# A change to a kernel

A Trainium2 kernel in Tile. Each change is traced through the code before it is run; then its result is given, and at the end why.

## The inputs

From the reference program:

~~~python
D_MODEL = 1024
BATCH = 1
SEQ = 2048
DEPTH = 1
D_MIX = D_MODEL
DN_WIDTH = D_MIX // 2
DN_HEADS = 4
DN_HEAD_DIM = DN_WIDTH // DN_HEADS
CONV_K = 4
DN_CHUNK = 64
SGU_WIDTH = D_MIX - DN_WIDTH
SGU_GROUPS = 4
SGU_GROUP_DIM = SGU_WIDTH // SGU_GROUPS
SGU_CHUNK = 128
IN_COLS = 4 * DN_WIDTH + 2 * DN_HEADS + 2 * SGU_WIDTH
MOE_GROUPS = 8
EXPERTS_PER_GROUP = 8
N_EXPERTS = MOE_GROUPS * EXPERTS_PER_GROUP
TOP_K = 2
D_EXPERT = D_MODEL // 2
MOE_BLOCK = 128
DEEPNORM_ALPHA = (2.0 * DEPTH) ** 0.25
DEEPNORM_BETA = (8.0 * DEPTH) ** -0.25
LN_EPS = 1e-5
RMS_EPS = 1e-6
kernel_name = "hybrid_deltanet_sgu_hmoe_deepnorm"
_first_inputs = setup_inputs
_narrow_inputs = setup_inputs
~~~

The reference program's inputs, by name, type and shape:

~~~text
x: float32 [1, 2048, 1024]
w_in: float32 [1, 1024, 3080]
conv_w: float32 [1, 4, 1536]
a_log: float32 [1, 4]
dt_bias: float32 [1, 4]
dn_norm_w: float32 [1, 128]
sgu_ln_g: float32 [1, 512]
sgu_ln_b: float32 [1, 512]
w_spatial: float32 [1, 4, 128, 128]
b_spatial: float32 [1, 4, 128]
w_out: float32 [1, 1024, 1024]
ln1_g: float32 [1, 1024]
ln1_b: float32 [1, 1024]
w_router_group: float32 [1, 1024, 8]
b_router_group: float32 [1, 8]
w_router_expert: float32 [1, 1024, 64]
b_router_expert: float32 [1, 64]
w_gate: float32 [1, 64, 1024, 512]
w_up: float32 [1, 64, 1024, 512]
w_down: float32 [1, 64, 512, 1024]
ln2_g: float32 [1, 1024]
ln2_b: float32 [1, 1024]
~~~

## The kernel

This version passes the check below. Parts that the changes do not touch are left out, as marked.

~~~python
from contextlib import ExitStack
import numpy as np
import concourse.bass as bass
import concourse.tile as tile
from concourse import mybir
from concourse.masks import make_identity
F32 = mybir.dt.float32
FR = mybir.dt.float32r
BF = mybir.dt.bfloat16
I32 = mybir.dt.int32
U32 = mybir.dt.uint32
AF = mybir.ActivationFunctionType
OP = mybir.AluOpType
AX = mybir.AxisListType
PSUM = bass.MemoryType.PSUM
P = 128
D = 1024
S = 2048
NT = S // P
CH = 512
NCH = S // CH
TPC = CH // P
H = 4
KD = D // P
NE = 64
DE = 512
# ... lines 27 to 29 left out
NF, NPER, PLACES = 4, 5, "ppppBbppmmmmm"
PER = len(PLACES)
PAIR, MID = PLACES.count("p"), PLACES.count("m")
LAST = NPER * (1 + MID)
UNITS = NF + NPER * PER
RING = 12, 14
# ... lines 36 to 38 left out
    at = [z for z in range(PER) if z == 0 or PLACES[z] != PLACES[z - 1]]
# ... lines 40 to 47 left out
def bc(ap, shape):
    return ap.to_broadcast(shape)
# ... lines 50 to 52 left out
class Threads:
# ... lines 54 to 56 left out
    def add(self, gen, prio, delay=0):
        s = [prio, self.t + delay, gen, True]
        self.side.append(s)
# ... lines 60 to 92 left out
class K:
    def __init__(self, tc, ins, out, scr):
        self.tc, self.nc, self.i, self.out, self.scr = tc, tc.nc, ins, out, scr
    def split(self, hi, lo, src, engine=None):
        nc = self.nc
        nc.scalar.activation(hi, src, AF.Copy)
# ... lines 99 to 104 left out
    def consts(self, pool):
        nc = self.nc
        self.ident = pool.tile([P, P], F32, name="ident")
        make_identity(nc, self.ident)
        self.half = pool.tile([P, 16], F32, name="half")
        nc.vector.memset(self.half, -0.5)
    def rpow(self, out, in_, w):
        self.nc.gpsimd.tensor_tensor(out, in_, self.half[:, :w], OP.pow)
    def mixer(self, base, keep, moe_load):
        tc, nc, I = self.tc, self.nc, self.i
        ident = self.ident
        hb = [P, H, P]
        CB = 16
        NB = P // CB
        W = TPC * H
        sh = [P, TPC, H]
# ... lines 121 to 123 left out
        def pool(ctx, name, bufs, side, space=None):
            kw = {"space": space} if space is not None else {}
            return ctx.enter_context(tc.tile_pool(name=name, bufs=bufs, side=side, reuse_waits="tile", **kw))
        fp = pool(right, "m_f", 4, "right")
        tp = pool(right, "m_t", 2, "right")
        sp = pool(right, "m_s", 2, "right")
        psall = ExitStack()
        psb = pool(psall, "m_pb", 4, "left", PSUM)
        psd = pool(psall, "m_pd", 4, "left", PSUM)
        cp = pool(left, "m_c", 1, "left")
        xp = pool(left, "m_x", 4, "left")
        wp = pool(left, "m_w", 2, "left")
        bp = pool(left, "m_b", 2, "left")
# ... lines 137 to 140 left out
        def mask(m):
            return bc(m.unsqueeze(1), hb)
        def rows(v):
            return bc(v.unsqueeze(2), hb)
        class Feed:
# ... lines 146 to 150 left out
            def load(f):
                while f.next_load < len(f.src) and f.next_load < f.next_split + f.depth:
# ... lines 153 to 156 left out
                    f.raw.append(rv)
                    f.next_load += 1
            def split(f):
                ap, n, width, dst = f.src[f.next_split]
                if dst is None:
                    hi = f.wp.tile([P, f.width], FR, tag="hi", bufs=f.parts, name="whi")[:, :n * width].rearrange("p (k n) -> p k n", k=n)
                    lo = f.wp.tile([P, f.width], FR, tag="lo", bufs=f.parts, name="wlo")[:, :n * width].rearrange("p (k n) -> p k n", k=n)
                else:
                    hi, lo = dst()
                f.load()
                self.split(hi, lo, f.raw.pop(0))
                f.out.append((hi, lo))
                f.next_split += 1
                f.load()
            def get(f):
                f.next_get += 1
                while f.next_split < min(f.limit, f.next_get + f.ahead):
                    f.split()
                return f.out.pop(0)
        GV = [(0, 4), (4, 4)]
        ORDER = list(range(16, 20)) + list(range(16))
        PART = [5, 15]
        for j in range(2):
            ORDER.insert(ORDER.index(PART[j]), 20 + j)
        def xtile():
            return (xp.tile([P, 2, CH], FR, tag="xh", name="xh"), xp.tile([P, 2, CH], FR, tag="xl", name="xl"))
        def pieces(c):
            xq = [(I["xT"][c, :, 2 * q:2 * q + 2, :], 2, CH, xtile) for q in range(4)]
            wv = [(I["w_v"][0, :, k:k + n, :], n, 260, None) for k, n in GV]
            pcs = [xq[0], wv[0], xq[1], xq[2], wv[1], xq[3]]
            pcs += [(I["w_v"][1, :, k:k + n, :], n, 260, None) for k, n in GV]
            for m in ORDER:
                pcs.append((I["w_out"][:, 2 * c + m - 20:2 * c + m - 19, :], 1, D, None) if m >= 20 else (I["w_q"][m], KD, P, None))
            return pcs
        def part_out(o, j):
            hi, lo = o.feed.get()
            nc.sync.dma_start(self.scr["w"][0][:, 2 * o.c + j, :], hi[:, 0, :].bitcast(F32))
            nc.sync.dma_start(self.scr["w"][1][:, 2 * o.c + j, :], lo[:, 0, :].bitcast(F32))
        feed = Feed(wp, [p for c in range(NCH) for p in pieces(c)], 3)
        feed.load()
        feed.split()
        feed.split()
        ones = cp.tile([P, P], F32, name="ones")
        nc.vector.memset(ones, 1.0)
        tri = cp.tile([P, P], F32, name="tri")
        nc.gpsimd.affine_select(tri, ones, pattern=[[1, P]], compare_op=OP.is_ge, fill=0.0,
                                base=0, channel_multiplier=-1)
        gts = cp.tile([P, P], F32, name="gts")
        nc.gpsimd.affine_select(gts, ones, pattern=[[-1, P]], compare_op=OP.is_gt, fill=0.0,
                                base=0, channel_multiplier=1)
        convw = cp.tile([P, 12, 4], F32, name="convw")
        nc.sync.dma_start(convw, I["conv_w"])
        alog = cp.tile([P, H], F32, name="alog")
        nc.sync.dma_start(alog, I["a_log"].partition_broadcast(P))
        dtb = cp.tile([P, H], F32, name="dtb")
        nc.sync.dma_start(dtb, I["dt_b"].partition_broadcast(P))
        sgg = cp.tile([P, H], F32, name="sgg")
        nc.sync.dma_start(sgg, I["sgu_g"])
        sgb = cp.tile([P, H], F32, name="sgb")
        nc.sync.dma_start(sgb, I["sgu_b"])
        dnw = cp.tile([P, 1], F32, name="dnw")
        nc.sync.dma_start(dnw, I["dn_w"])
        wsT = cp.tile(hb, F32, name="wsT")
        nc.sync.dma_start(wsT, I["w_sp"])
        cst = cp.tile(hb, F32, name="cst")
        nc.sync.dma_start(cst.rearrange("p g t -> p (g t)"), I["b_sp"].partition_broadcast(P))
        fill = bp.tile([P, CH + 3], I32, tag="pj", name="fill")[:, :CH]
        blk = {P: ones}
# ... lines 225 to 230 stand in the diff
        def setup():
            nc.gpsimd.affine_select(wsT, wsT, pattern=[[0, H], [1, P]], compare_op=OP.is_ge, fill=0.0,
                                    base=0, channel_multiplier=-1)
            nc.gpsimd.memset(fill, SENT)
            nc.vector.memset(carry, 0.0)
            nc.vector.memset(St[0], 0.0)
            nc.vector.memset(hpos, 0.5)
            for b in (16, 32, 64):
                t = cp.tile([P, P], F32, name=f"blk{b}")
                tv = t.rearrange("p (a c) -> p a c", c=b)
                nc.gpsimd.affine_select(tv, ones.rearrange("p (a c) -> p a c", c=b),
                                        pattern=[[-b, P // b], [0, b]], compare_op=OP.is_ge,
                                        fill=0.0, base=0, channel_multiplier=1)
# ... lines 244 to 249 stand in the diff
                nc.vector.tensor_tensor(t, t, gts, OP.mult)
                bm[b] = t
                for z in range(2):
                    hf[b, z] = cp.tile([P, 1], F32, name=f"hf{b}_{z}")
                nc.vector.tensor_reduce(hf[b, 1], t, AX.X, OP.max)
                nc.vector.tensor_scalar(hf[b, 0], hf[b, 1], -1.0, 1.0, op0=OP.mult, op1=OP.add)
            nc.gpsimd.affine_select(id16, bc(ones[:, 0:1].unsqueeze(2), [P, CB, CB]), pattern=[[1, CB], [-1, CB]],
                                    compare_op=OP.is_equal, fill=0.0, base=0, channel_multiplier=0)
            nc.scalar.activation(alog, alog, AF.Exp)
        def setup_cst():
            pr = psd.tile([P, 512], F32, tag="dn", name="prs")
            nc.tensor.matmul(pr, ones, wsT.rearrange("p g t -> p (g t)"), start=True, stop=True)
            for g in range(H):
                nc.vector.scalar_tensor_tensor(cst[:, g, :], pr[:, g * P:(g + 1) * P], sgb[:, g:g + 1], cst[:, g, :],
                                               OP.mult, OP.add)
        prefills = []
        tv = self.scr["tab"].rearrange("(p r) c -> p (r c)", p=P)
        for z in range(2):
            prefills.append((tv[:, z * 2048:(z + 1) * 2048], bc(fill.unsqueeze(1), [P, 4, 512])))
        def four(lhsT, rhs, name):
            p = psd.tile(hb, F32, tag="dn", name=name)
            for h in range(H):
                nc.tensor.matmul(p[:, h, :], lhsT(h), rhs(h), start=True, stop=True)
            return p
        def tfour(src, name):
            p = psd.tile(hb, F32, tag="dn", name=name)
            for h in range(H):
                nc.tensor.transpose(p[:, h, :], src(h), ident)
            return p
        def sumsq(pt, out4):
            sq = tp.tile(hb, F32, tag="ta", bufs=5, name="sq")
            nc.scalar.activation(sq, pt, AF.Square)
            nc.vector.tensor_reduce(out4, sq, AX.X, OP.add)
        class O:
            pass
        def xsl(t, k, s):
            return t[k // 2][:, k % 2, s]
        def xpiece(o, q):
            while len(o.xh) <= q:
                h, l = o.feed.get()
                o.xh.append(h), o.xl.append(l)
        def tokmajor(o, width, fin):
            ps = [psb.tile([P, 512], F32, tag="big", name="pz") for _ in range(TPC)]
            for k in range(KD):
                xpiece(o, k // 2)
                if k % 4 == 0:
                    hi, lo = o.feed.get()
                for t in range(TPC):
                    ts = slice(t * P, (t + 1) * P)
                    self.mm3(ps[t][:, :width], xsl(o.xh, k, ts), xsl(o.xl, k, ts), hi[:, k % 4, :], lo[:, k % 4, :],
                             k == 0, k == KD - 1)
                    yield 3 * width * 0.42
            for t in range(TPC):
                fin(t, ps[t])
        def chmajor(o, m, fin, last=False):
            if m in PART:
                part_out(o, PART.index(m))
            hi, lo = o.feed.get()
            if o.late is not None:
                o.late()
                o.late = None
            ps = psb.tile([P, 512], F32, tag="big", name="pm")
            for k in range(KD):
                self.mm3(ps, hi[:, k, :], lo[:, k, :], xsl(o.xh, k, slice(0, CH)), xsl(o.xl, k, slice(0, CH)),
                         k == 0, k == KD - 1)
                yield 650
                if last and k in (2, 3, 5) and o.feed.next_split < len(o.feed.src):
                    o.feed.split()
            fin(ps)
        def conv(o, m, out):
            def fin(ps):
                pj = bp.tile([P, CH + 3], F32, tag="pj", name="pj")
                nc.gpsimd.tensor_copy(pj[:, :3], carry[:, m, :])
                nc.scalar.activation(pj[:, 3:], ps, AF.Copy)
                nc.scalar.activation(out, ps, AF.Copy, scale=convw[:, m, 3:4])
# ... lines 325 to 335 left out
        def main_a(o, prev, side, done):
            if prev is not None:
                done(prev.vp)
            o.ba = sp.tile([P, TPC, 8], F32, tag="ba", name="ba", bufs=1)
            o.vg = [bp.tile([P, 512], F32, tag="kv", name="vg", bufs=5) for _ in range(TPC)]
# ... lines 341 to 354 left out
            o.uT = bp.tile([P, H, CH], F32, tag="G", name="uT", bufs=1)
# ... lines 356 to 360 left out
        def main_b(o, prev, side, done):
# ... lines 362 to 364 left out
            for h in range(H):
# ... lines 366 to 368 left out
                ks.append(bp.tile([P, CH], F32, tag="kv", name="kT", bufs=5))
# ... lines 370 to 373 left out
            for h in range(H):
# ... lines 375 to 377 left out
                v = bp.tile([P, CH], F32, tag="kv", name="vT", bufs=5)
                vs.append(v)
# ... lines 380 to 382 left out
            o.qT = [fp.tile([P, CH], F32, tag="qT", name="qT") for _ in range(H)]
# ... lines 384 to 389 left out
            o.zT = fp.tile([P, H, CH], F32, tag="zT", name="zT", bufs=1)
# ... lines 391 to 398 left out
        def gate_norm(o):
            o.mv, o.rs = [], []
            for t in range(TPC):
                mv = sp.tile([P, H, 2], F32, tag="mv", bufs=4, name="mv")
                for g in range(H):
                    st = sp.tile([P, 6], F32, tag="st", name="st")
                    nc.vector.bn_stats(st, o.vg[t][:, g * P:(g + 1) * P])
                    nc.vector.bn_aggr(mv[:, g, :], st)
                rs = sp.tile([P, H], F32, tag="rs", bufs=4, name="rs")
                nc.vector.tensor_scalar(rs, mv[:, :, 1], LN_EPS, None, op0=OP.add)
                self.rpow(rs, rs, H)
                o.mv.append(mv), o.rs.append(rs)
                yield 0, 500
            for t in range(TPC):
                for g in range(H):
                    gs = slice(g * P, (g + 1) * P)
# ... lines 415 to 417 left out
        def gating(o):
            for t in range(TPC):
                pm = four(lambda g: o.vg[t][:, g * P:(g + 1) * P], lambda g: wsT[:, g, :], "pmx")
                yt = tp.tile(hb, F32, tag="ta", bufs=5, name="yts")
# ... lines 422 to 425 left out
                nc.sync.dma_start(self.scr["yT"][o.c, :, 4:8, t * P:(t + 1) * P], yt)
        def gates(o):
            ba = o.ba
            g3 = sp.tile(sh, F32, tag="g3", name="g3", bufs=1)
            ab = sp.tile(sh, F32, tag="gab", name="gab", bufs=1)
            mx = sp.tile(sh, F32, tag="gmx", name="gmx", bufs=1)
            be = sp.tile(sh, F32, tag="be", name="be", bufs=1)
            bsq = o.bsq = sp.tile(sh, F32, tag="bsq", name="bsq", bufs=1)
            nc.vector.tensor_tensor(g3, ba[:, :, 4:8], bc(dtb.unsqueeze(1), sh), OP.add)
# ... lines 435 to 440 left out
            nc.vector.scalar_tensor_tensor(g3, ab, -1.0, bc(alog.unsqueeze(1), sh), OP.mult, OP.mult)
# ... lines 442 to 446 left out
            pg = psd.tile([P, 512], F32, tag="dn", name="pg")
            nc.tensor.matmul(pg[:, 0:16], tri, gf, start=True, stop=True)
            nc.tensor.matmul(pg[:, 16:32], gts, gf, start=True, stop=True)
            nc.tensor.matmul(pg[:, 32:48], ones, gf, start=True, stop=True)
            o.eg = sp.tile([P, 3, TPC, H], F32, tag="eg", name="eg")
# ... lines 452 to 454 left out
            for t in range(TPC):
                gm = tp.tile(hb, F32, tag="ta", bufs=5, name="gm")
                nc.vector.tensor_tensor(gm, mask(tri), rows(g3[:, t, :]), OP.mult)
                gms.append(gm)
            yield 500, 6500
            for t in range(TPC):
                yield from scanned(o, t)
                pd = psd.tile([P, 512], F32, tag="dn", name="pd")
                nc.tensor.matmul(pd, gts, gms[t].rearrange("p h i -> p (h i)"), start=True, stop=True)
                d = fp.tile(hb, F32, tag="dec", name="dec")
                nc.scalar.activation(d.rearrange("p h i -> p (h i)"), pd, AF.Exp)
                nc.gpsimd.affine_select(d, d, pattern=[[0, H], [1, P]], compare_op=OP.is_ge, fill=0.0,
                                        base=0, channel_multiplier=-1)
                o.dec.append(d)
                yield 860, 0
        def blocks(d):
            return d.rearrange("w b r s -> (b r) w s")
        def scanned(o, t):
            while o.prev is not None and o.prev.tiles <= t:
                yield 0, 500
        def after(s):
            while s[3]:
                yield 0, 500
        def ktrans(o, ks):
            o.kt = [fp.tile(hb, F32, tag="kt", name="kt") for _ in range(TPC)]
            rk = o.rk = sp.tile(sh, F32, tag="rk", name="rk", bufs=1)
            for t in range(TPC):
                yield from scanned(o, t)
                pt = tfour(lambda h: ks[h][:, t * P:(t + 1) * P], "ptk")
                nc.scalar.activation(o.kt[t], pt, AF.Copy)
                sumsq(pt, rk[:, t, :])
                yield 440, 5000
        def kprep(o):
            o.ktT = []
            G = o.G = bp.tile([P, TPC, H, P], F32, tag="G", name="G", bufs=1)
            Gc = sp.tile([P, W, CB], F32, tag="Gc", name="Gc", bufs=1)
            rk = o.rk
            rkf = rk.rearrange("p t h -> p (t h)")
            nc.vector.tensor_scalar(rkf, rkf, RMS_EPS, None, op0=OP.add)
            self.rpow(rkf, rkf, W)
            yield 0, 4000
            nc.vector.tensor_tensor(rkf, rkf, o.bsq.rearrange("p t h -> p (t h)"), OP.mult)
            for t in range(TPC):
                nc.vector.tensor_tensor(o.kt[t], o.kt[t], rows(rk[:, t, :]), OP.mult)
                if t % 2:
                    yield 0, 1500
            for t in range(TPC):
                p2 = tfour(lambda h: o.kt[t][:, h, :], "p2")
                kT = fp.tile(hb, F32, tag="ktT", name="ktT")
                nc.scalar.activation(kT, p2, AF.Copy)
                o.ktT.append(kT)
                yield 440, 500 if t < 3 else 0
            for t in range(TPC):
                kT = o.ktT[t]
                pk = four(lambda h: kT[:, h, :], lambda h: kT[:, h, :], "pk")
                nc.scalar.activation(G[:, t], pk, AF.Copy)
                gd = tp.tile(hb, F32, tag="ta", bufs=5, name="gd")
                nc.gpsimd.tensor_tensor(gd, G[:, t], mask(blk[CB]), OP.mult)
                nc.vector.tensor_reduce(Gc[:, t * H:(t + 1) * H, :], gd.rearrange("p h (b s) -> p h s b", s=CB), AX.X, OP.add)
                yield 870, 500 if t < 3 else 3000
            nc.sync.dma_start(blocks(self.scr["blk"][0]), Gc)
            yield 0, 3500
            L = sp.tile([P, CB, CB], F32, tag="L", name="L", bufs=1)
            nc.sync.dma_start(L, self.scr["blk"][0].rearrange("w b r s -> (w b) r s"))
            o.L = L
        def merge(o):
            yield 0, 5000
            Tt = sp.tile([P, CB, CB], F32, tag="Tt", name="Tt", bufs=1)
            nc.vector.tensor_copy(Tt, id16)
            pr = sp.tile([P, CB, CB], F32, tag="pr", name="pr", bufs=1)
            for i in range(1, CB):
                nc.vector.tensor_tensor(pr[:, :i, :i], Tt[:, :i, :i], bc(o.L[:, i:i + 1, :i], [P, i, i]), OP.mult)
                nc.vector.tensor_reduce(Tt[:, :i, i], pr[:, :i, :i], AX.X, OP.add, negate=True)
                yield 0, 1000
            Ti = sp.tile([P, CB, CB], F32, tag="L", name="Ti", bufs=1)
            nc.vector.tensor_copy(Ti, Tt.rearrange("p c i -> p i c"))
            XYc = []
            yield 0, 1000
# ... lines 533 to 585 stand in the diff
            for i in range(9 + TPC):
                for t in range(TPC):
                    if 0 <= i - t < 9:
                        pe = next(st[t])
                        yield pe, (0, 500, 0, 0)[t]
        def vprep(o, vs):
            o.vb = []
            for t in range(TPC):
                pt = tfour(lambda h: vs[h][:, t * P:(t + 1) * P], "ptv")
                v = fp.tile(hb, F32, tag="vb", name="vb")
                nc.vector.tensor_tensor(v, pt, rows(o.bsq[:, t, :]), OP.mult)
                o.vb.append(v)
                yield 440, 500
        def qprep(o):
            o.rq = rq = sp.tile([P, TPC, H], F32, tag="rq", name="rq")
            for t in range(TPC):
                pt = tfour(lambda h: o.qT[h][:, t * P:(t + 1) * P], "ptq")
                sumsq(pt, rq[:, t, :])
                yield 440, 500
            rqf = rq.rearrange("p t h -> p (t h)")
            nc.vector.tensor_scalar(rqf, rqf, RMS_EPS, float(P), op0=OP.add, op1=OP.mult)
            self.rpow(rqf, rqf, W)
            o.rq2 = sp.tile([P, TPC, H], F32, tag="rq2", name="rq2")
            nc.vector.tensor_tensor(o.rq2, rq, rq, OP.mult)
        def attn(o):
            o.at = []
            for t in range(TPC):
                tsl = slice(t * P, (t + 1) * P)
                pa = four(lambda h: o.ktT[t][:, h, :], lambda h: o.qT[h][:, tsl], "pa")
                nc.vector.tensor_tensor(o.dec[t], pa, o.dec[t], OP.mult)
                o.at.append(o.dec[t])
                yield 870, 0
        def scan(o):
            o.outs = []
            def out(t, y, ro):
                nc.vector.tensor_tensor(ro, ro, o.rq[:, t, :], OP.mult)
                nc.vector.tensor_tensor(y, y, rows(ro), OP.mult)
                yield 0, 8000
                py = tfour(lambda h: y[:, h, :], "pyt")
                yt = tp.tile(hb, F32, tag="ta", bufs=5, name="ytd")
                nc.vector.tensor_tensor(yt, py, o.zT[:, :, t * P:(t + 1) * P], OP.mult)
                yield 440, 5000
                nc.sync.dma_start(self.scr["yT"][o.c, :, 0:4, t * P:(t + 1) * P], yt)
            for t in range(TPC):
                tsl = slice(t * P, (t + 1) * P)
                S0, S1 = St[t % 2], St[(t + 1) % 2]
                pp = four(lambda h: o.ktT[t][:, h, :], lambda h: S0[:, h, :], "pp")
                R = tp.tile(hb, F32, tag="R", bufs=1, name="R")
                nc.vector.tensor_tensor(R, pp, rows(o.eg[:, 0, t, :]), OP.mult)
                nc.vector.tensor_tensor(R, o.vb[t], R, OP.subtract)
                po = four(lambda h: o.qT[h][:, tsl], lambda h: S0[:, h, :], "po")
                nc.gpsimd.tensor_tensor(o.kt[t], o.kt[t], rows(o.eg[:, 1, t, :]), OP.mult)
                yield 1740, 1500
                y = tp.tile(hb, F32, tag="o", name="o")
                nc.vector.tensor_tensor(y, po, rows(o.eg[:, 0, t, :]), OP.mult)
                pv = four(lambda h: o.T[t][:, h, :], lambda h: R[:, h, :], "pv")
                V = tp.tile(hb, F32, tag="V", bufs=1, name="V")
                nc.scalar.activation(V, pv, AF.Copy)
                yield 870, 3500
                pS = four(lambda h: o.kt[t][:, h, :], lambda h: V[:, h, :], "pS")
                for h in range(H):
                    nc.vector.scalar_tensor_tensor(S1[:, h, :], S0[:, h, :], o.eg[:, 2, t, h:h + 1], pS[:, h, :],
                                                   OP.mult, OP.add)
                p4 = four(lambda h: o.at[t][:, h, :], lambda h: V[:, h, :], "p4")
                o.tiles = t + 1
                nc.vector.tensor_tensor(y, y, p4, OP.add)
                ro = sp.tile([P, H], F32, tag="ro", name="ro")
# ... lines 653 to 656 left out
                o.outs.append(run.add(out(t, y, ro), 1, 5500))
# ... lines 658 to 673 left out
        cp2 = pool(base, "o_c", 1, "left")
        yp = pool(base, "o_y", 4, "left")
        wp2 = pool(base, "o_w", 2, "left")
        bp2 = pool(base, "o_b", 2, "left")
        sp2 = pool(base, "o_s", 1, "left")
# ... lines 679 to 689 left out
        nc.gpsimd.iota(io64, pattern=[[1, NE]], base=0, channel_multiplier=0, allow_small_or_imprecise_dtypes=True)
        rec = cp2.tile([P, NT, 2, 4], I32, name="rec")
        nc.gpsimd.iota(rec[:, :, :, 0], pattern=[[P, NT], [0, 2]], base=0, channel_multiplier=1)
        nc.gpsimd.iota(rec[:, :, :, 2], pattern=[[2 * P, NT], [1, 2]], base=0, channel_multiplier=2)
# ... lines 694 to 698 left out
        nc.gpsimd.affine_select(lts, onesb, pattern=[[1, P]], compare_op=OP.is_gt, fill=0.0,
                                base=0, channel_multiplier=-1)
# ... lines 701 to 710 left out
        for c, t0, nt in units:
            kp = 1024 // (nt * P)
            pcs += [(self.scr["yT"][c, :, k:k + kp, t0 * P:(t0 + nt) * P], kp, nt * P, ytile(kp, nt * P)) for k in range(0, KD, kp)]
        feed = Feed(wp2, pcs, 0, ahead=0, width=1024)
        wq, kept = [], {}
        def wload():
# ... lines 717 to 720 left out
            for j in range(2):
                nc.sync.dma_start(q[j].bitcast(F32), self.scr["w"][j][:, k:k + 2, z * 512:(z + 1) * 512])
            if u == KEPT:
                kept[z, k] = q
            wq.append(q)
# ... lines 726 to 733 left out
        loads = [lambda i=i, k=k: keep["ring"][i].append(self.load1(i, k)) for i, k in list(in_use(NF))[:NR]]
        def main_c(o, side):
# ... lines 736 to 739 left out
            def residual(t):
                rows_of.append((o, t))
# ... lines 742 to 745 left out
                o.xr.append(bp2.tile([P, D], F32, tag="xr", bufs=NXR, name="xr"))
                nc.sync.dma_start(o.xr[t], I["x"][tt * P:(tt + 1) * P, :])
            for z in range(2):
                ps = [psb.tile([P, 512], F32, tag="big", name="po2") for _ in range(nt)]
                for k in range(KD):
                    if z == 0 and k % kp == 0:
                        yy.append(feed.get())
# ... lines 753 to 769 left out
                zz = slice(z * 512, (z + 1) * 512)
# ... lines 771 to 773 left out
            bc = side(logits(o), 2, 13000)
            o.rt = side(chain(after(bc), *([after(o.before.rt)] if o.before is not None else []), route(o)), 3)
        def norm(o):
# ... lines 777 to 784 left out
            if o.last:
                for t, xr in enumerate(o.xr):
# ... lines 787 to 802 left out
        def logits(o):
            c, t0, nt = o.unit
            t0 += c * TPC
            o.pl = psd.tile([P, TPC, 72], F32, tag="dn", name="pl")
            for t, xr in enumerate(o.xr):
# ... lines 808 to 810 left out
                for z in range(2):
                    pt = tfour(lambda k: xr[:, (4 * z + k) * P:(4 * z + k + 1) * P], "pt")
                    nc.scalar.activation(hT[:, 4 * z:4 * z + 4, :], pt, AF.Copy)
                yield 880, 2500
                (nc.scalar if o.last else nc.sync).dma_start(self.scr["h"][(t0 + t) * P:(t0 + t + 1) * P, :], xr)
# ... lines 816 to 819 left out
        def route(o):
            c, t0, nt = o.unit
            lg = sp2.tile([P, TPC, 72], F32, tag="lg", name="lg")[:, :nt]
            nc.vector.tensor_tensor(lg, o.pl[:, :nt], bc(br.unsqueeze(1), [P, nt, 72]), OP.add)
            yield from self.route(c * TPC + t0, lg, sp2, psd, io64, rec, onesb, lts, eacc, scat)
        prev.sc = run.add(chain(attn(prev), scan(prev)), 0)
        before = None
# ... lines 827 to 831 left out
        for u, unit in enumerate(units):
# ... lines 833 to 850 left out
        self.plan(keep, cp2, psd, plan, onesb, eacc)
        psall.close()
    def plan_consts(self, keep, cp):
        nc = self.nc
        per = [P, NPER, PER]
        c = {}
        def iota(name, shape, pattern, base, mult, sl=None, dt=F32):
            if name not in c:
                c[name] = cp.tile(shape, dt, name="p" + name)
            nc.gpsimd.iota(c[name] if sl is None else c[name][:, :, sl], pattern=pattern, base=base,
                           channel_multiplier=mult, allow_small_or_imprecise_dtypes=True)
        for a, b in places():
            kind, nth = PLACES[a], PLACES[:a].count(PLACES[a])
            if kind in "pm":
                n, first = (PAIR, LAST) if kind == "p" else (MID, NPER)
                iota("rank", per, [[n, NPER], [1, b - a]], first + nth, 0, slice(a, b))
            else:
                iota("rank", per, [[1, NPER], [0, 1]], 0, 0, slice(a, b))
        iota("base", per, [[0, NPER], [0, PER]], 0, NE)
        z = PLACES.index("b")
        iota("base", per, [[0, NPER], [0, 1]], P * NE, NE, slice(z, z + 1))
        nc.gpsimd.iota(keep["rows"][:, :NF], pattern=[[1, NF]], base=0, channel_multiplier=NE)
# ... lines 873 to 878 left out
    def plan(self, keep, cp, psd, c, onesb, eacc):
        nc = self.nc
        LB = UNITS - NF
        pc = psd.tile([P, NE], F32, tag="dn", name="pc")
        nc.tensor.matmul(pc, onesb, eacc, start=True, stop=True)
        pcc = psd.tile([NE, 1], F32, tag="dn", name="pcc")
# ... lines 885 to 888 left out
        more = cp.tile([NE, NE], BF, name="more")
        nc.vector.tensor_scalar(more, key[:NE], kc, None, op0=OP.is_lt)
        prc = psd.tile([NE, 1], F32, tag="dn", name="prc")
        nc.tensor.matmul(prc, more, onesb[:NE, 0:1], start=True, stop=True)
        prr = psd.tile([P, NE], F32, tag="dn", name="prr")
# ... lines 894 to 898 left out
        pp = psd.tile([P, LB], F32, tag="dn", name="pperm")
# ... lines 900 to 902 left out
        nc.vector.tensor_tensor(rows, pp.rearrange("p (a b) -> p a b", b=PER), c["base"], OP.add)
# ... lines 904 to 909 left out
        nc.vector.tensor_scalar(t, prr, float(NPER), float(P), op0=OP.is_lt, op1=OP.mult)
        nc.vector.tensor_scalar(cap, prr, float(LAST), -float(h), op0=OP.is_ge, op1=OP.mult)
        nc.vector.tensor_tensor(cap, cap, t, OP.add)
        nc.vector.memset(cap[:, :NF], 0.0)
        nc.vector.tensor_scalar(cap, cap, float(P), None, op0=OP.add)
# ... lines 915 to 919 left out
        nc.vector.tensor_reduce(n, ov, AX.X, OP.add)
        nc.vector.tensor_copy(keep["n"], n)
    def route(self, t0, lg, sp, psd, io64, rec, onesb, lts, eacc, scat):
        tc, nc = self.tc, self.nc
        T = lg.shape[1]
        def s3(n, tag, dt=F32):
            return sp.tile([P, TPC, n], dt, tag=tag, name=tag)[:, :T]
        gm, gi = s3(8, "gm"), s3(8, "gi", U32)
        for t in range(T):
# ... lines 929 to 934 left out
        nc.vector.tensor_tensor(oh, bc(io64[:, 0:8].unsqueeze(1), [P, T, 8]), bc(gf, [P, T, 8]), OP.is_equal)
        ex = s3(8, "ex")
        nc.vector.tensor_tensor(ex, lg[:, :, 0:8], bc(gm[:, :, 0:1], [P, T, 8]), OP.subtract)
# ... lines 938 to 940 left out
        for t in range(T):
            nc.vector.tensor_tensor(wm[:, t, :].rearrange("p (g e) -> p g e", g=8),
                                    lg[:, t, 8:72].rearrange("p (g e) -> p g e", g=8),
                                    bc(oh[:, t, :].unsqueeze(2), [P, 8, 8]), OP.mult)
        yield 0, 0
        wi = s3(8, "wi")
        nc.vector.tensor_reduce(wi, wm.rearrange("p t (g e) -> p t e g", g=8), AX.X, OP.add)
        em, ei = s3(8, "em"), s3(8, "ei", U32)
        for t in range(T):
# ... lines 950 to 954 left out
        nc.vector.scalar_tensor_tensor(ee, bc(gf, [P, T, 2]), 8.0, ee, OP.mult, OP.add)
# ... lines 956 to 959 left out
        E = sp.tile([P, TPC, 2, NE], F32, tag="E", name="E")[:, :T]
        EB = s3(64, "EB", BF)
        for t in range(T):
            nc.vector.tensor_tensor(E[:, t], bc(io64.unsqueeze(1), [P, 2, NE]), bc(ee[:, t, :].unsqueeze(2), [P, 2, NE]), OP.is_equal)
        nc.vector.tensor_tensor(EB, E[:, :, 0, :], E[:, :, 1, :], OP.add)
        yield 0, 5500
        pp = psd.tile([P, T, NE], F32, tag="dn", name="pp2")
        for t in range(T):
# ... lines 968 to 972 left out
        nc.vector.tensor_reduce(pg, ex, AX.X, OP.add)
# ... lines 974 to 976 left out
        w2 = rec[:, t0:t0 + T, :, 1].bitcast(F32)
# ... lines 978 to 984 left out
        for t in range(T):
            nc.vector.tensor_tensor(E[:, t], E[:, t], bc(pp[:, t, :].unsqueeze(1), [P, 2, NE]), OP.mult)
        nc.vector.tensor_reduce(po, E, AX.X, OP.add)
        yield 0, 3000
        row = sp.tile([P, TPC, 2], I32, tag="row", bufs=6, name="row")[:, :T]
        rowv = s3(2, "rowv", I32)
        nc.vector.scalar_tensor_tensor(rowv, po, float(NE), ee, OP.mult, OP.add)
        for t in range(T):
            nc.vector.tensor_tensor(eacc, eacc, EB[:, t, :], OP.add)
        yield 0, 3000
        for t in range(T):
            for j in range(2):
                nc.gpsimd.tensor_copy(row[:, t, j:j + 1], rowv[:, t, j:j + 1])
                ins = nc.gpsimd.indirect_dma_start(
                    out=self.scr["tab"], out_offset=bass.IndirectOffsetOnAxis(ap=row[:, t, j:j + 1].bitcast(U32), axis=0),
# ... lines 1000 to 1003 left out
                scat.append(ins)
    def phase3(self, ctx, keep, gb):
        tc, nc, I = self.tc, self.nc, self.i
# ... lines 1007 to 1010 left out
        cp = ctx.enter_context(tc.tile_pool(name="p3c", bufs=1))
        wp = ctx.enter_context(tc.tile_pool(name="p3w", bufs=LEAD + 1))
        tp = ctx.enter_context(tc.tile_pool(name="p3t", bufs=2))
# ... lines 1014 to 1016 left out
        ident = self.ident
# ... lines 1018 to 1025 left out
        def table(i, rows):
            nc.gpsimd.indirect_dma_start(out=tix[:, i, :], out_offset=None, in_=self.scr["tab"], in_offset=ioff(rows),
                                         bounds_check=S * NE - 1, oob_is_err=False)
        def further():
# ... lines 1030 to 1041 left out
            nc.gpsimd.iota(li, pattern=[[1, NL + 1]], base=0, channel_multiplier=0, allow_small_or_imprecise_dtypes=True)
            io = cp.tile([P, NE], F32, name="io")
            nc.gpsimd.iota(io, pattern=[[1, NE]], base=0, channel_multiplier=0, allow_small_or_imprecise_dtypes=True)
            for z in range(0, NL + 1, 8):
                n = min(8, NL + 1 - z)
                zz = slice(z, z + n)
                t = tp.tile([P, 512], F32, tag="lt", name="lt", bufs=1).rearrange("p (l e) -> p l e", e=NE)[:, :n]
                full = [P, n, NE]
                nc.vector.tensor_tensor(t, bc(src.unsqueeze(1), full), bc(li[:, zz].unsqueeze(2), full), OP.is_le)
                nc.vector.tensor_reduce(el[:, zz], t, AX.X, OP.add)
                nc.vector.tensor_tensor(t, t, bc(ov.unsqueeze(1), full), OP.mult)
                nc.vector.tensor_reduce(bl[:, zz], t, AX.X, OP.add)
                nc.vector.tensor_tensor(t, bc(io.unsqueeze(1), full), bc(el[:, zz].unsqueeze(2), full), OP.is_equal)
                nc.vector.tensor_tensor(t, t, bc(keep["cap"].unsqueeze(1), full), OP.mult)
                nc.vector.tensor_reduce(bb[:, zz], t, AX.X, OP.add)
# ... lines 1057 to 1059 left out
            nc.gpsimd.iota(pt64, pattern=[[0, 1]], base=0, channel_multiplier=NE, allow_small_or_imprecise_dtypes=True)
            nc.vector.scalar_tensor_tensor(bl, bl, float(NE), bc(pt64, [P, NL + 1]), OP.mult, OP.add)
            wrow = cp.tile([P, 12], F32, name="wrow")
            nc.gpsimd.iota(wrow, pattern=[[1, 12]], base=0, channel_multiplier=12, allow_small_or_imprecise_dtypes=True)
            nc.vector.tensor_tensor(bl, bl, el, OP.add)
            nc.vector.tensor_scalar(li, el, float(NE), float(S * NE), op0=OP.is_ge, op1=OP.mult)
            nc.vector.tensor_tensor(lists[0][:, :, 12], bl, li, OP.add)
            nc.vector.scalar_tensor_tensor(lists[0][:, :, :12], bc(el.unsqueeze(2), [P, NL + 1, 12]), float(P * 12),
                                           bc(wrow.unsqueeze(1), [P, NL + 1, 12]), OP.mult, OP.add)
# ... lines 1069 to 1086 left out
        def run(lo, hi, ring):
            blocks, todo = [], []
            for i in range(lo, hi):
# ... lines 1090 to 1094 left out
                g.two = j == "p"
                g.units = [i, i + 1] if g.two else [i]
                g.again = j == "b"
                g.keeps = j == "B"
                g.idx = tix[:, i, :]
                g.ws = blocks[-1].ws if g.again else [list(ring.get(u, ())) for u in g.units]
                g.x = XG[len(blocks) % NX]
                g.n = len(blocks)
                blocks.append(g)
            queue = []
            for n, k in in_use(len(blocks)):
                g = blocks[n]
                if not g.two:
                    queue.append((g, k))
                if not g.again and k >= len(g.ws[0]):
                    todo += [(g, s, k) for s in range(len(g.units))]
            def loads():
                while todo and self.room() is not None:
                    g, s, k = todo.pop(0)
                    g.ws[s].append(load1(g.units[s], k))
# ... lines 1115 to 1118 left out
            def ahead(n=LEAD):
                while queue and len(waiting) < n and len(queue[0][0].ws[0]) > queue[0][1]:
# ... lines 1121 to 1123 left out
                    waiting.append((hi_, lo_))
# ... lines 1125 to 1131 left out
            def after(g, n):
                n += g.n
                return blocks[n] if n < len(blocks) else None
# ... lines 1135 to 1138 left out
            def rows(g):
                if g is not None:
                    nc.gpsimd.indirect_dma_start(out=g.x, out_offset=None, in_=self.scr["h"],
                                                 in_offset=ioff(g.idx[:, 0:1]), bounds_check=S - 1, oob_is_err=False)
            def transp(g):
                if g is None:
                    return
                if g.two:
                    g.xT = tp.tile([P, KD, P], F32, tag="xh", name="exT")
                else:
                    g.xh = tp.tile([P, KD, P], FR, tag="xh", name="exh")
                    g.xl = tp.tile([P, KD, P], FR, tag="xl", name="exl")
                for z in range(2):
                    pt = ps_t.tile([P, 4, P], F32, tag="tr", name="ept")
                    for k in range(4):
                        nc.tensor.transpose(pt[:, k, :], g.x[:, (4 * z + k) * P:(4 * z + k + 1) * P], ident)
                    zs = slice(4 * z, 4 * z + 4)
                    if g.two:
                        nc.scalar.activation(g.xT[:, zs, :], pt, AF.Copy)
                    else:
                        self.split(g.xh[:, zs, :], g.xl[:, zs, :], pt)
            def residual(g):
                if g is not None:
                    g.f = tp.tile([P, D], F32, tag="f", name="f", bufs=3)
                    nc.scalar.activation(g.f, g.x, AF.Identity, scale=g.idx[:, 3:4].bitcast(F32))
            H2 = P // 2
            two = [slice(0, H2), slice(H2, P)]
            def gate_up(g, k):
# ... lines 1167 to 1169 left out
                if g.two:
                    for z, ps in enumerate((g.pg, g.pu)):
                        for s, r in enumerate(two):
# ... lines 1173 to 1180 left out
            def hidden(g):
                g.sg = tp.tile([P, DE], F32, tag="sg", name="sg")
                nc.scalar.activation(g.sg, g.pg, AF.Silu)
                nc.vector.tensor_tensor(g.sg, g.sg, g.pu, OP.mult)
            def hidden_t(g):
# ... lines 1186 to 1188 left out
                for k in range(4):
                    nc.tensor.transpose(pt[:, k, :], g.sg[:, k * P:(k + 1) * P], ident)
                if g.two:
                    g.hT = tp.tile([P, 4, P], F32, tag="hT0", name="hTw")
                    nc.scalar.activation(g.hT, pt, AF.Copy)
                else:
                    g.hT = [tp.tile([P, 4, P], FR, tag=f"hT{z}", name=f"hT{z}") for z in range(2)]
                    self.split(*g.hT, pt)
                g.pd = [ps_d.tile([P, 512], F32, tag="dn", name="epd") for _ in range(2)]
            def down(g, k):
                if g is None:
                    return
                halves = [(g.pd[z], slice(z * 512, (z + 1) * 512)) for z in range(2)]
                if g.two:
                    for pd, zz in halves:
                        for s, r in enumerate(two):
# ... lines 1205 to 1214 left out
            def weigh(g):
                if g is None:
                    return
                for z in range(2):
                    zz = slice(z * 512, (z + 1) * 512)
                    nc.vector.scalar_tensor_tensor(g.f[:, zz], g.pd[z], g.idx[:, 1:2].bitcast(F32), g.f[:, zz], OP.mult, OP.add)
                ins = nc.gpsimd.indirect_dma_start(out=self.scr["y"], out_offset=ioff(g.idx[:, 2:3]), in_=g.f,
# ... lines 1222 to 1225 left out
                scatters.append(ins)
            loads()
            for n in range(4):
                slots(after(blocks[0], n))
                if n < 2:
                    rows(after(blocks[0], n))
            transp(blocks[0])
            ahead()
            for n in range(len(blocks) + 2):
                g, before, behind, nxt = (blocks[j] if 0 <= j < len(blocks) else None for j in (n, n - 1, n - 2, n + 1))
# ... lines 1236 to 1259 left out
        reg = nc.alloc_registers("blocks")
# ... lines 1261 to 1276 left out
    def norm2(self, ctx, g2, b2):
        tc, nc, I = self.tc, self.nc, self.i
        yp = ctx.enter_context(tc.tile_pool(name="p4y", bufs=NT))
        sp = ctx.enter_context(tc.tile_pool(name="p4s", bufs=4))
        y = self.scr["y"].rearrange("(t j) d -> t j d", j=2)
# ... lines 1282 to 1288 left out
        def stats(t, f):
# ... lines 1290 to 1292 left out
            st, rs = sp.tile([P, 2, 6], F32, tag="st", name="st4"), sp.tile([P, 2], F32, tag="rs", name="rs4")
            for z in range(2):
                nc.vector.bn_stats(st[:, z, :], o[:, z * 512:(z + 1) * 512])
            mv = sp.tile([P, 2], F32, tag="mv", name="mv4")
# ... lines 1297 to 1313 left out
        with tc.manual_schedule():
            todo = [load(t) for t in range(NT)]
            work = []
            for t in range(NT + 2):
                if t < NT:
                    work.append(stats(t, todo[t]))
# ... lines 1320 to 1325 left out
    def run(self):
        tc = self.tc
        with ExitStack() as ctx:
            cp = ctx.enter_context(tc.tile_pool(name="base", bufs=1, side="left"))
# ... lines 1330 to 1335 left out
            with ExitStack() as base:
                with tc.manual_schedule():
                    self.mixer(base, keep, lambda: self.ring(ring))
# ... lines 1339 to 1345 left out
    def ring(self, ctx):
        n = len(self.rp)
        self.rp.append(ctx.enter_context(self.tc.tile_pool(name=f"p3r{n}", bufs=RING[n], side="right", reuse_waits="tile")))
    def room(self):
        for n, h in enumerate(self.held):
            if len(h) < RING[n] or h[0] in self.freed:
                return n
    def piece(self):
# ... lines 1354 to 1358 left out
        h.append(t.name)
# ... lines 1360 to 1364 left out
def layout(inputs):
# ... lines 1366 to 1369 left out
    o["xT"] = x.T.reshape(KD, P, NCH, CH).transpose(2, 1, 0, 3)
# ... lines 1371 to 1379 left out
    o["sgu_g"], o["sgu_b"] = (a[n][0].reshape(H, P).T for n in ("sgu_ln_g", "sgu_ln_b"))
# ... lines 1381 to 1387 left out
    dn = a["w_down"][0].reshape(NE, DE // P, P, D)
    o["w_e"] = np.concatenate([gu, dn], 1).transpose(0, 2, 1, 3)
# ... lines 1390 to 1392 left out
def kernel(**inputs):
# ... lines 1394 to 1399 left out
    with tile.TileContext(nc) as tc:
        scr = {"yT": tc.dram_tile([NCH, P, KD, CH], F32, name="scr_yT"),
               "h": tc.dram_tile([S, D], F32, name="scr_h"),
               "y": tc.dram_tile([2 * S, D], F32, name="scr_y"),
               "blk": [tc.dram_tile([TPC * H, 8, 16, 16], F32, name=f"scr_blk{z}") for z in range(3)],
               "w": [tc.dram_tile([P, KD, D], F32, name=f"scr_w{z}") for z in range(2)],
               "tab": tc.dram_tile([S * NE, 4], I32, name="scr_tab")}
        K(tc, ins, out, scr).run()
    r = _run(nc, [{"in_" + k: v for k, v in arrays.items()}], core_ids=[0])
    return r.results[0]["out_0"].reshape(1, S, D)
~~~

## The check

Each version is built for the chip and then run in the instruction-level simulator with its race detector on. The run must end, and the outputs must be finite and agree with the reference within bounds. A version can fail by a data race, a semaphore race, a deadlock, NaN or inf, wrong values, a read of memory that it has not written, or a refusal by the build. The simulator fills memory that was never written with NaN and refuses most reads of bytes that still belong to an earlier tile. Tile gives a tile its slot at its first write; tiles of one tag take their slots in the order in which the code first writes them, while other ready work may be reordered; a deadlock over slots is found when the kernel is built. The race detector takes semaphore waits and drains, with what follows from them, as order. Queue order serves between TensorE's matmuls and transposes, except in the row-tile case below; on another engine it does not order a compute instruction's write after an earlier compute instruction's read, whatever the distance. It also counts as data races, when nothing orders them, two engines on one PSUM bank and 32-partition quadrant, reads included; two matmuls from different row tiles of one tiling mode into one bank and quadrant; and two Pool instructions in which different Q7 cores both read or both write the same 16 partitions, the cores being counted from each operand's start partition. A wait on an engine's compute instruction covers its earlier compute instructions. Most reads of SBUF or PSUM bytes last written under another tensor's name are refused, padding included.

## Change 1, to the kernel above

~~~diff
--- before.py
+++ after.py
@@ -225,6 +225,7 @@
         hf = {}
         bm = {}
         id16 = cp.tile([P, CB, CB], F32, name="id16")
+        blkF = cp.tile([P, P], F32, name="blkF")
         hpos = cp.tile([P, 16], F32, name="hpos")
         carry = cp.tile([P, 12, 3], F32, name="carry")
         St = [sp.tile(hb, F32, name=f"S{z}", bufs=1) for z in range(2)]
@@ -244,6 +245,14 @@
                 nc.gpsimd.affine_select(tv, tv, pattern=[[b, P // b], [0, b]], compare_op=OP.is_ge,
                                         fill=0.0, base=b - 1, channel_multiplier=-1)
                 blk[b] = t
+            nc.vector.memset(blkF, 0.0)
+            for z in range(2):
+                r = slice(z * P // 2, (z + 1) * P // 2)
+                tv = blkF[r].rearrange("p (n two s) -> p n two s", two=2, s=CB)[:, :, 0, :]
+                nc.gpsimd.affine_select(tv, bc(ones[r, 0:1].unsqueeze(2), [P // 2, NB // 2, CB]),
+                                        pattern=[[-CB, NB // 2], [0, CB]], compare_op=OP.is_ge, fill=0.0, base=0, channel_multiplier=1)
+                nc.gpsimd.affine_select(tv, tv, pattern=[[CB, NB // 2], [0, CB]], compare_op=OP.is_ge, fill=0.0,
+                                        base=CB - 1, channel_multiplier=-1)
             for b in (16, 32, 64):
                 t = cp.tile([P, P], F32, name=f"bm{b}")
                 nc.vector.tensor_tensor(t, blk[2 * b], blk[b], OP.subtract)
@@ -533,53 +542,64 @@
             for z, src in enumerate((Tt, Ti)):
                 nc.sync.dma_start(self.scr["blk"][1 + z].rearrange("w b r s -> (w b) r s"), src)
             yield 0, 3500
-            for z in range(2):
-                d = sp.tile([P, W, CB], F32, tag=("Gc", "pr")[z], name=f"xy{z}", bufs=1)
-                nc.sync.dma_start(d, blocks(self.scr["blk"][1 + z]))
-                XYc.append(d)
-            yield 0, 4000
+            Xc = sp.tile([P, W, CB], F32, tag="Gc", name="xc", bufs=1)
+            nc.sync.dma_start(Xc, blocks(self.scr["blk"][1]))
+            Yc = sp.tile([P, W // 2, CB], F32, tag="pr", name="yc", bufs=1)
+            v = self.scr["blk"][2].rearrange("(v hp) (e two) r s -> hp two e r v s", hp=2, two=2)
+            for hp in range(2):
+                for e in range(NB // 2):
+                    r = hp * P // 2 + e * CB
+                    nc.sync.dma_start(Yc[r:r + CB], v[hp, 0, e])
+            yield 0, 7500
             o.T = []
-            def expand(m, c, b):
-                nc.vector.tensor_tensor(m.rearrange("p h (n s) -> p h n s", s=b), bc(c.unsqueeze(2), [P, H, P // b, b]),
-                                        bc(blk[b].rearrange("p (n s) -> p n s", s=b).unsqueeze(1), [P, H, P // b, b]), OP.mult)
+            H2, HP = H // 2, P // 2
+            half = [slice(z * HP, (z + 1) * HP) for z in range(2)]
+            def first(m, b):
+                return m.rearrange("p h (n two s) -> p h n two s", two=2, s=b)[:, :, :, 0, :]
             def bmask(t, b):
-                B = bp.tile(hb, F32, tag="B", name="B", bufs=3)
-                nc.gpsimd.tensor_tensor(B, o.G[:, t], mask(bm[b]), OP.mult)
+                B = bp.tile([P, H, HP], F32, tag="B", name="B", bufs=3)
+                nc.gpsimd.tensor_tensor(B.rearrange("p h (n s) -> p h n s", s=b), first(o.G[:, t], b),
+                                        bc(first(bm[b].unsqueeze(1), b), [P, H, HP // b, b]), OP.mult)
                 return B
-            def narrow(lhsT, rhs, b, name):
-                p = psd.tile([P, 512], F32, tag="dn", name=name)[:, :H * b].rearrange("p (h s) -> p h s", s=b)
-                for h in range(H):
-                    nc.tensor.matmul(p[:, h, :], lhsT[:, h, :], rhs[:, h, :], start=True, stop=True)
-                return p
             def steps(t):
-                X, Yc = (c[:, t * H:(t + 1) * H, :] for c in XYc)
+                X = Xc[:, t * H:(t + 1) * H, :]
                 B = bmask(t, CB)
-                Y = bp.tile(hb, F32, tag="Y", name="Y", bufs=TPC)
-                expand(Y, Yc, CB)
+                Y = bp.tile([P, H2, P], F32, tag="Y", name="Y", bufs=TPC)
+                sh = [P, H2, NB, CB]
+                nc.vector.tensor_tensor(Y.rearrange("p h (n s) -> p h n s", s=CB), bc(Yc[:, t * H2:(t + 1) * H2, :].unsqueeze(2), sh),
+                                        bc(blkF.rearrange("p (n s) -> p n s", s=CB).unsqueeze(1), sh), OP.mult)
                 yield 0
                 for b in (16, 32, 64):
-                    p1 = narrow(B, X, b, "pq")
-                    Q = bp.tile([P, H, P // 2], F32, tag="Q", name="Q")[:, :, :b]
+                    p1 = psd.tile([P, 512], F32, tag="dn", name="pq")[:, :H2 * b].rearrange("p (h s) -> p h s", s=b)
+                    for h in range(H):
+                        nc.tensor.matmul(p1[half[h % 2], h // 2, :], B[:, h, :], X[:, h, :], start=True, stop=True)
+                    Q = bp.tile([P, H2, P // 2], F32, tag="Q", name="Q")[:, :, :b]
                     nc.scalar.activation(Q, p1, AF.Copy)
                     yield 250
-                    p2 = narrow(Y, Q, b, "pxq")
+                    p2 = psd.tile([P, 512], F32, tag="dn", name="pxq")[:, :H * b].rearrange("p (h s) -> p h s", s=b)
+                    for h in range(H):
+                        nc.tensor.matmul(p2[:, h, :], Y[half[h % 2], h // 2, :], Q[half[h % 2], h // 2, :], start=True, stop=True)
                     if b < 64:
                         B = bmask(t, 2 * b)
                         N = bp.tile([P, H, 2 * b], F32, tag=f"X{2 * b}", name="X", bufs=TPC)
                     else:
+                        o.T.append(fp.tile(hb, F32, tag="T", name="T"))
                         N = o.T[t]
                     nc.vector.tensor_scalar(N[:, :, :b], X, hf[b, 0], None, op0=OP.mult)
                     nc.vector.scalar_tensor_tensor(N[:, :, b:], X, hf[b, 1], p2, OP.mult, OP.subtract)
                     X = N
-                    if b == 16:
-                        o.T.append(fp.tile(hb, F32, tag="T", name="T"))
                     if b < 64:
-                        expand(o.T[t], X, 2 * b)
+                        Tf = bp.tile([P, H, HP], F32, tag="Tf", name="Tf", bufs=3)
+                        sh = [P, H, HP // (2 * b), 2 * b]
+                        nc.vector.tensor_tensor(Tf.rearrange("p h (n s) -> p h n s", s=2 * b), bc(X.unsqueeze(2), sh),
+                                                bc(first(blk[2 * b].unsqueeze(1), 2 * b), sh), OP.mult)
                     else:
                         nc.gpsimd.tensor_tensor(o.T[t], o.T[t], o.dec[t], OP.mult)
                     yield 250
                     if b < 64:
-                        p3 = tfour(lambda h: o.T[t][:, h, :], "py")
+                        p3 = psd.tile([P, 512], F32, tag="dn", name="py")[:, :H2 * P].rearrange("p (h s) -> p h s", s=P)
+                        for h in range(H):
+                            nc.tensor.matmul(p3[half[h % 2], h // 2, :], Tf[:, h, :], ident, start=True, stop=True)
                         nc.scalar.activation(Y, p3, AF.Copy)
                         yield 440
             st = [steps(t) for t in range(TPC)]
~~~

### Trace

1. The diff, hunk by hunk.
- Hunk 1 adds `blkF`, [128,128] F32, in `cp`.
- Hunk 2 zeroes `blkF` on VectorE and adds four Pool `affine_select`s, on partitions 0–63 and 64–127, the first of each pair reading `ones[r, 0:1]`.
- Hunk 3 loads `Xc` (tag Gc) and `Yc` ([128,8,16], tag pr, eight DMAs). It halves `B` to [128,4,64] and `Y` to [128,2,128], and makes `Q` [128,2,64]. It rewrites the matmuls into `p1`, `p2`, `p3` (tag dn, one bank each), adds `Tf` (bufs=3) and moves the `o.T` allocation to b=64.

2. Is `blkF` written before it is read? `nc.vector.memset(blkF, 0.0)` covers all bytes, and the selects refill the even 16-column blocks. With channels counted from the slice start, the conditions are p−16n ≥ 0 and 15−p+16n ≥ 0, so channel p keeps n = p//16, n = 0..3. The Trainium skill does not say whether the channel index for z=1 counts from 64 or from 0. That affects values only; every byte is written either way.

3. Do Pool cores cross on `ones`? For z=1 the operand starts at partition 64, so cores 0–3 read partitions 64–127. The `blk64` select before it and the `id16` select after it read those partitions with cores 4–7. The second z=0 select reads what the first wrote, and the second z=1 select does likewise. A wait on each first select covers the earlier Pool instructions and separates these reads of `ones`. The order rests on Tile placing those same-engine waits, so a race here is possible but not shown.

4. Is `Yc` fully written? `r = hp * P // 2 + e * CB` gives 0, 16, 32, 48 for hp=0 and 64, 80, 96, 112 for hp=1. Each DMA fills 16 partitions × [8,16], so all 128 partitions are covered. The source index w = 4t+h splits as v = 2t+h//2 and hp = h%2. This matches `Yc[:, t * H2:(t + 1) * H2, :]` and `half[h % 2]`. `Yc` takes the single pr slot after the last `tensor_reduce` reads `pr`, which is earlier in code order, so nothing cycles.

5. Shapes of `bmask`. For b=16, `first` gives [128,4,4,16] and `B` is viewed as n=4, s=16. For b=32 it is n=2, s=32, and for b=64 it is n=1, s=64. All operands are SBUF tiles starting at partition 0, legal for Pool. The `Y` product has shape [128,2,8,16] on both inputs and writes the whole tile.

6. The `p1` matmuls: `nc.tensor.matmul(p1[half[h % 2], h // 2, :], B[:, h, :], X[:, h, :], start=True, stop=True)`. K=128 from partition 0 and M=64. At b=16, h=0 writes partitions 0–63, columns 0–15; h=1 writes 64–127, columns 0–15; h=2 and h=3 write columns 16–31. These are column tiles of one row tile, so queue order serves. Each `start=True` clears bits and leaves data, and nothing accumulates. The copy into `Q` reads 128 × 2b columns, all of them written.

7. The `p2` matmuls: `nc.tensor.matmul(p2[:, h, :], Y[half[h % 2], h // 2, :], Q[half[h % 2], h // 2, :], start=True, stop=True)`. First trip, t=0, b=16:
- h=0: operands on partitions 0–63, K=64, M=128, output partitions 0–127, columns 0–15.
- h=1: operands on partitions 64–127, output partitions 0–127, columns 16–31.
- h=2: operands 0–63, columns 32–47. h=3: operands 64–127, columns 48–63.
At b=32 the columns are 0–127, and at b=64 they are 0–255. In every case they lie inside the one [128,512] F32 tile `pxq`, which is a single bank.

8. Are h=0 and h=1 different row tiles? The Trainium skill, "TensorE: Matmul & The Clock Gate", states that the row position of a tile follows the start partition of `lhsT` and `rhs`, and that matmuls on distinct row groups run concurrently. So h=0 is row tile 0 and h=1 is row tile 64, both in the 64×128 mode, and both write all four quadrants of the bank. The Trainium skill, "PSUM — Partial Sum Buffer", states that different row tiles may not use one bank at the same time, that software must synchronise them, and that disjoint columns do not avoid the collision.

9. Does anything order them? The loop `for h in range(H)` issues the four back to back with no yield, drain or wait. Both h=0 and h=1 depend on the same single ScalarE write of `Q` and the same write of `Y`, so h=1 gains no wait that follows from h=0's completion. Tile gives two TensorE instructions queue order only, and the check excludes queue order across row tiles. The removed `narrow` used K=128 operands from partition 0, one row tile, which is why it needed no more. The pair h=0, h=1 is therefore an unordered same-bank, same-quadrant write on every schedule, first in chunk 0, t=0, b=16.

10. The `p3` matmuls: `Tf[:, h, :]` is [128,64] and `ident` is [128,128], so the output is 64 partitions × 128 columns at h//2. K=128 keeps one row tile, as in step 6. The output start 0 or 64 is a legal column position, and 256 columns fit the bank. The copy into `Y` reads only written columns. At b=16 `Tf` is viewed [128,4,2,32] and at b=32 [128,4,1,64], equal to `first(blk[2 * b]…)`.

11. Slots. `Tf` of tile t is written at step 2 (trip i = t+2) and read at step 3 (trip t+3); again at steps 5 and 6. In trip 5, t=0 writes its second `Tf`, t=2 reads its first, and t=3 writes its first. At most three are live against bufs=3, and each slot's readers come earlier in code than the next writer. `o.T[t]` is appended at step 8, in order t=0..3, so the index is right. It is fully written by the two halves of `N` before the Pool multiply, and its first write comes later than before, which eases tag T.

12. Space. `B` saves 3 KiB, `Y` 4 KiB and `Q` 1 KiB per partition; `Tf` adds 3 KiB and `blkF` 512 B. The total shrinks, and the PSUM tile count is unchanged.

13. Weighing. No printed line gives a build refusal, a slot cycle or an unwritten read. The `ones` crossing of step 3 is only possible, and it would also be a data race. The channel index of step 2 could only spoil values, which are judged at the end. The row-tile conflict of steps 7–9 is certain and is met in the first `merge`. The forecast is a data race on the `pxq` bank between the matmuls for h=0 and h=1.

Verdict before the run: it fails with a data race (chance of passing: 6 in 100).

### Result

The version failed with a data race.

~~~text
PsumBankConflict: PSUM bank conflict (core 0): PE WRITE(pxq_1643) and the earlier PE WRITE(pxq_1643) both use PSUM bank 6, partitions 0-31, and nothing orders them: the earlier instruction is PE instruction #769 and engine PE is only synchronized with PE instructions through #765. PSUM collision: two Tensor Engine matmuls from different row tiles (stationary operands at SBUF partitions 0 and 64, tiling mode 64x128) write the same PSUM bank quadrant (partitions 0-127 and 0-127) without ordering. The PE array runs different row tiles of one tiling mode concurrently; on trn2 this is NRT error 1004 (PSUM_COLLISION) at 4 or more fp32 columns per matmul and silently wrong sums at 1-2 columns.
Prior Instruction I-1644 :  PE Matmult wait:S[Activation_49]>=111 out=[dt.float32@pxq_1643_set:[[512, 128], [1, 16]]] in=[dt.float32@Q_1628_set:[[128, 64], [1, 16]], dt.float32@Y_1621_set:[[256, 64], [1, 128]]] start_tensor_calc=True stop_tensor_calc=True tile_size=(64, 128) tile_position=(0, 0) 
Current Instruction I-1645 :  PE Matmult out=[dt.float32@pxq_1643_set+16:[[512, 128], [1, 16]]] in=[dt.float32@Q_1628_set+8192:[[128, 64], [1, 16]], dt.float32@Y_1621_set+16384:[[256, 64], [1, 128]]] start_tensor_calc=True stop_tensor_calc=True tile_size=(64, 128) tile_position=(64, 0) 
~~~

## Trying a fix

Steps 7 to 9 found this fault. PE I-1644 is h=0 at tile_position (0, 0) and I-1645 is h=1 at (64, 0), 16 columns further in `pxq_1643`, bank 6. A repair must give each row half its own bank, which two `dn` tiles supply.

~~~diff
--- before.py
+++ after.py
@@ -577,7 +577,7 @@
                     nc.scalar.activation(Q, p1, AF.Copy)
                     yield 250
-                    p2 = psd.tile([P, 512], F32, tag="dn", name="pxq")[:, :H * b].rearrange("p (h s) -> p h s", s=b)
+                    p2 = [psd.tile([P, 512], F32, tag="dn", name=f"pxq{z}")[:, :H2 * b].rearrange("p (h s) -> p h s", s=b) for z in range(2)]
                     for h in range(H):
-                        nc.tensor.matmul(p2[:, h, :], Y[half[h % 2], h // 2, :], Q[half[h % 2], h // 2, :], start=True, stop=True)
+                        nc.tensor.matmul(p2[h % 2][:, h // 2, :], Y[half[h % 2], h // 2, :], Q[half[h % 2], h // 2, :], start=True, stop=True)
                     if b < 64:
                         B = bmask(t, 2 * b)
@@ -587,5 +587,7 @@
                         N = o.T[t]
                     nc.vector.tensor_scalar(N[:, :, :b], X, hf[b, 0], None, op0=OP.mult)
-                    nc.vector.scalar_tensor_tensor(N[:, :, b:], X, hf[b, 1], p2, OP.mult, OP.subtract)
+                    for z in range(2):
+                        Nz, Xz = (m.rearrange("p (q two) s -> p q two s", two=2)[:, :, z, :] for m in (N, X))
+                        nc.vector.scalar_tensor_tensor(Nz[:, :, b:], Xz, hf[b, 1], p2[z], OP.mult, OP.subtract)
                     X = N
                     if b < 64:
~~~

Each bank now takes matmuls of one row tile only, and reuse of a slot waits for its VectorE reader. The `dn` tag has four one-bank slots; the pair takes two, both read in the same segment, so a slot deadlock looks unlikely. The split reads keep head h = 2q + z. Remaining risks are the channel index of the `blkF` selects at partition 64, which could spoil values, and a fault in left-out lines. Chance of passing: 82 in 100.

The patched version passed the check.

The run confirms that two banks end the conflict, that four `dn` slots suffice and that the values hold, the sliced `blkF` selects included; the patched version was not run on a chip. "Each bank now takes matmuls of one row tile only" holds for one tile's life: slots are reused, behind the VectorE read. "A repair must give each row half its own bank" is too strict: a wait between matmuls of different row tiles, or operands that all lie in one row tile, would also end the conflict. The patch cures the fault and keeps the half-row matmuls. It takes a second `dn` slot and splits one VectorE instruction per trip.

## Why change 1 failed

The rule that decides the case comes from the message and from the Trainium skill, "PSUM — Partial Sum Buffer": different row tiles must not write one bank × quadrant at once, and software must order them. By the message, at 16 columns per matmul the collision is error 1004 on trn2. Before the change, `narrow` contracted over all 128 partitions, so its matmuls shared one row tile and queue order served.

The trace in hindsight. Steps 7 to 9 decided it, and they hold.

Step 12 is right in "`Q` 1 KiB": `bp` is made with bufs 2 and each `Q` shrinks from 1024 B to 512 B. Its unchanged PSUM tile count is that of the change; the patched version takes one `dn` tile more per trip.

The doubt of step 2 is settled by the passing run: the z=1 selects give right values as sliced, so their channel index counts from the slice start. The race that step 3 thought possible did not show in either run. As to step 11's claim on tag T, no slot deadlock was found.

To carry over. When a change slices matmul operands by partition (here at starts 0 and 64), check whether matmuls of different row tiles write the same PSUM bank and 32-partition quadrant. Within one tiling mode, disjoint columns and queue order do not separate them; they need separate banks or quadrants, a wait or an explicit drain, or operands that keep them in one row tile.
